# A change to a kernel

A Trainium2 kernel in Tile. Each change is traced through the code before it is run; then its result is given, and at the end why.

## The inputs

From the reference program:

~~~python
D_MODEL = 1024
BATCH = 1
SEQ = 256
DEPTH = 1
MIX_WIDTH = D_MODEL
GMLP_WIDTH = MIX_WIDTH // 2
RWKV_WIDTH = MIX_WIDTH - GMLP_WIDTH
HEAD_DIM = 64
GMLP_HEADS = GMLP_WIDTH // HEAD_DIM
RWKV_HEADS = RWKV_WIDTH // HEAD_DIM
CHUNK = 128
DECAY_LORA = 32
ICLR_LORA = 32
GATE_LORA = 96
RWKV_PROJ = 3 * RWKV_WIDTH + DECAY_LORA + ICLR_LORA + GATE_LORA
IN_WIDTH = 2 * GMLP_WIDTH + RWKV_PROJ
N_GROUPS = 4
EXPERTS_PER_GROUP = 8
N_EXPERTS = N_GROUPS * EXPERTS_PER_GROUP
TOP_K = 2
EXPERT_HIDDEN = 512
MOE_BLOCK = 128
RMS_EPS = 1e-6
LN_EPS = 1e-5
GN_EPS = 64e-5
DEPTH_2 = 2
N_HEADS = 16
HEAD_DIM_2 = D_MODEL // N_HEADS
D_FF = ((8 * D_MODEL // 3 + 127) // 128) * 128
CONV_WIDTH = 3
Q_BLOCK = 128
N_MIXERS = 2
N_MOD = 6
N_SB_LAYERS = (DEPTH_2 + 1) // 2
N_FOX_LAYERS = DEPTH_2 // 2
_drawn_inputs = setup_inputs
def setup_inputs(seed=0):
    out = dict(first_inputs(seed))
    for name, value in second_inputs(seed + 1).items():
        if name != "x":
            out[name + "_2"] = value
    return out
def setup_inputs(seed=0):
    import zlib
    import numpy as np
    out = dict(_drawn_inputs(seed))
    spreads = {}
    factors = {'ada_b': 3.933,
     'norm1_g': 2.835,
     'gmlp_ln_w': 6.356,
     'gmlp_ln_b': 8.0,
     'gmlp_bs': 2.789,
     'rwkv_w2': 5.931,
     'rwkv_k_k': 39.128,
     'rwkv_k_a': 4.669,
     'rwkv_gn_w': 6.802,
     'rwkv_gn_b': 47.864,
     'norm2_g': 3.02,
     'router_group_b': 8.0,
     'router_expert_b': 8.0,
     'g_mix_post_2': 2.745,
     'g_ffn_post_2': 2.895,
     'b_conv_2': 7.998}
    for name, (base, spread) in spreads.items():
        noise = np.random.default_rng([zlib.crc32(name.encode()), seed]).standard_normal(out[name].shape)
        drawn = base * np.exp(spread * noise) if base else spread * noise
        out[name] = __import__('jax').numpy.asarray(drawn.astype(out[name].dtype))
    for name, factor in factors.items():
        out[name] = (out[name] * factor).astype(out[name].dtype)
    return out
~~~

## The kernel

This version passes the check below. Parts that the changes do not touch are left out, as marked.

~~~python
import math
from contextlib import ExitStack
from functools import partial
from itertools import accumulate, chain, count
import numpy as np
import concourse.bass as bass
import concourse.tile as tile
from concourse import mybir
F32 = mybir.dt.float32
F32R = mybir.dt.float32r
BF16 = mybir.dt.bfloat16
I32 = mybir.dt.int32
AF = mybir.ActivationFunctionType
OP = mybir.AluOpType
PSUM = bass.MemoryType.PSUM
AX = mybir.AxisListType
D = 1024
S = 256
KT = 8
HD = 64
EPS = 1e-6
BIG = 6
MORE = 2
GROUPS = (range(0, 10), range(10, 16))
EARLY = {4: "em", 3: "ay", 11: "oo", 17: "xg"}
ORDER = (0, 1, 2, 5, 6, 7, 8, 9, 10, 3, 4, 11, 12, 13, 14, 15, 16, 17)
FILL_A = (0, 0, 2, 8, 0, 2)
FILL_P = (0, 4, 2)
FILL_E = 3
FILL = (((1, 1, 1, 1, 1, 2, 1, 0), 2, (1, 2, 1, 1, 1, 1, 1, 0) + (1,) * 10 + (0,) * 4, 3),
        ((0, 0, 0, 0, 1, 1, 0, 0), 2, (1,) * 4 + (0,) * 18, 0))
ENDV = (1, 2, 3, 4, 6, 7)
ENDO = (0, 2, 3, 7)
PREF = 2
PREL = 2
PREV = 3
ONACT = (1, 2, 3)
_E = mybir.EngineType
MAN = {_E.Activation, _E.DVE}
_N = dict(c=8, n1g=8, c2=8, bias=144, mu=14, a0=4, k_k=4, k_a=4, gn_w=4, gn_b=4, r_k=4, n2g=8, fng=8, mpre=16, fpre=16,
          mpost=16, fpost=16, gbs=8, b_fg=1, conv=176)
COLS = dict(zip(_N, accumulate(_N.values(), initial=0)))
NPAR = sum(_N.values())
def bcast_rows(ap, n=128):
    return bass.AP(tensor=ap.tensor, offset=ap.offset, ap=[[0, n]] + [list(x) for x in ap.ap])
def block(ctx, tc, A, out, dbg=None):
    nc = tc.nc
    PE, ACT, DVE, POOL, SP = nc.tensor, nc.scalar, nc.vector, nc.gpsimd, nc.sync
    const = ctx.enter_context(tc.tile_pool(name="const", bufs=1))
    ring = ctx.enter_context(tc.tile_pool(name="ring", bufs=6))
    slots = lambda p: partial(p.tile, tag="w")
    rings = [slots(ring)]
    bigp = ctx.enter_context(tc.tile_pool(name="big", bufs=BIG))
    def big8(name, shape, dt=F32):
        return bigp.tile(shape, dt, name=name, tag="w")
    split = []
    psum = ctx.enter_context(tc.tile_pool(name="psum", bufs=4, space=PSUM))
    def dump(name, ap):
        if dbg is not None:
            dbg(nc, name, ap)
    def pmm():
        return psum.tile([128, 512], F32, tag="mm", name="pmm")
    def pacc():
        return psum.tile([128, 512], F32, tag="acc", name="pacc")
    jp = const.tile([128, 128], F32, name="jp")
    POOL.iota(jp, pattern=[[1, 128]], base=0, channel_multiplier=-1, allow_small_or_imprecise_dtypes=True)
    ident = const.tile([128, 128], F32, name="ident")
    DVE.tensor_scalar(ident, jp, 0.0, None, op0=OP.is_equal)
    gte = const.tile([128, 2, 128], F32, name="gte")
    gt, ge = gte[:, 0, :], gte[:, 1, :]
    DVE.tensor_scalar(gt, jp, 0.0, None, op0=OP.is_gt)
    DVE.tensor_scalar(ge, jp, 0.0, None, op0=OP.is_ge)
    sel = const.tile([128, 1], F32, name="sel")
    DVE.tensor_tensor(sel, ident[:, 0:1], ident[:, 32:33], op=OP.add)
    DVE.tensor_tensor(sel, sel, ident[:, 64:65], op=OP.add)
    DVE.tensor_tensor(sel, sel, ident[:, 96:97], op=OP.add)
    par = const.tile([128, NPAR], F32, name="par")
    SP.dma_start(out=par, in_=A["par"])
    x_sb = const.tile([128, 2, D], F32, name="x_sb")
    for i in range(2):
        SP.dma_start(out=x_sb[:, i, :], in_=A["x"][0, 128 * i:128 * i + 128, :])
    def colr(key, n, o=0):
        return par[:, COLS[key] + o:COLS[key] + o + n]
    def col(key, i):
        return colr(key, 1, i)
    csil = const.tile([128, 8], F32, name="csil")
    ACT.activation(csil, colr("c2", 8), AF.Silu)
    cvec = [colr("c", 8), csil]
    wfr = const.tile([128, KT, 52], F32, name="wfr")
    wf, rw = wfr[:, :, 0:16], wfr[:, :, 16:52]
    rb = const.tile([128, 36], F32, name="rb")
    io8 = const.tile([128, 8], F32, name="io8")
    POOL.iota(io8, pattern=[[1, 8]], base=0, channel_multiplier=0, allow_small_or_imprecise_dtypes=True)
    slot = const.tile([128, 64], F32, name="slot")
    POOL.iota(slot, pattern=[[1, 64]], base=-1000, channel_multiplier=0, allow_small_or_imprecise_dtypes=True)
    ones = const.tile([128, 128], F32, name="ones")
    POOL.memset(ones, 1.0)
    def staging(shape, name):
        rings.append(rings.pop(0))
        return rings[-1](shape, F32, name=name)
    def load_cols(w, c0, n):
        t = staging([128, 8, 256], "wcols")
        SP.dma_start(out=t[:, :, 0:n], in_=w.rearrange("(k p) c -> p k c", p=128)[:, :, c0:c0 + n])
        return t
    def load_rows(w, r0, n=2):
        t = staging([128, 2, 1024], "wrows")
        SP.dma_start(out=t[:, 0:n, :], in_=w[r0:r0 + 128 * n, :].rearrange("(k p) c -> p k c", p=128))
        return t
    def load_runs(w, k, k0, n):
        t = staging([128, n, w.shape[1]], "wruns")
        SP.dma_start(out=t, in_=w.rearrange("(p k) c -> p k c", k=k)[:, k0:k0 + n, :])
        return t
    gate = []
    def split_w(src, ahead=False):
        sh = list(src.shape)
        n = sh[1] * sh[2]
        if ahead:
            hl = big8("hilo", [128, 2, 1024], F32R)
            hl = [hl[:, 0, :], hl[:, 1, :]]
        else:
            hl = [split[-1].tile([128, 1024], F32R, name="w" + t, tag=t) for t in ("hi", "lo")]
        hi, lo = (t[:, 0:n].rearrange("p (a b) -> p a b", a=sh[1]) for t in hl)
        with ExitStack() as behind:
            for i in gate:
                behind.enter_context(tc.issue_after(i))
            ACT.activation(hi, src, AF.Copy)
            (POOL if ahead else DVE).tensor_tensor(lo, src, hi.bitcast(F32), op=OP.subtract)
        return hi, lo
    gmp = ctx.enter_context(tc.tile_pool(name="gm", bufs=1))
    modc = const.tile([128, 18, 8], F32, name="modc")
    done = set()
    gv = [pmm]
    on_dve = []
    def modulation(w, which, m, r0, each=False):
        j = (r0 // 4) + m
        c = cvec[which]
        groups = lambda a: a.rearrange("p (a g j) -> p g a j", g=4, j=32)
        def products(p, lhsT, rhs, first, last):
            n = rhs.shape[1] // 4
            for g in range(4):
                PE.matmul(p[32 * g:32 * g + 32, 0:n].rearrange("p (a j) -> p a j", j=32), lhsT, groups(rhs)[:, g],
                          start=first, stop=last, skip_group_check=True)
        def columns(src, o):
            n = src.shape[1] // 32
            t = gmp.tile([128, 256], F32, name="gt")[:, 0:32 * n]
            DVE.transpose(out=t, in_=src)
            DVE.tensor_tensor(modc[:, j, o:o + n], t.rearrange("p (a i) -> p a i", i=32)[:, :, 0],
                              colr("bias", n, 8 * j + o), op=OP.add)
        cb = lambda kt: c[:, kt:kt + 1].to_broadcast([128, 32])
        if each:
            for q in range(4):
                wt = load_cols(w, 1024 * m + 256 * q, 256)
                p = pmm()
                for kt in range(KT):
                    products(p, cb(kt), wt[:, kt, :], kt == 0, kt == KT - 1)
# ... lines 156 to 158 left out
        else:
            dve = bool(on_dve)
            acc = on_dve[0].tile([128, 1024], F32, name="gm") if dve else gmp.tile([128, 256], F32, name="ga", bufs=2)
            for q in range(4):
                wt = load_rows(w[:, 1024 * m:1024 * m + 1024], 256 * q)
                if dve:
                    with ExitStack() as behind:
                        for i in gate:
                            behind.enter_context(tc.issue_after(i))
                        for kt in range(2 * q, 2 * q + 2):
                            if kt == 0:
                                DVE.tensor_scalar(acc, wt[:, 0, :], c[:, 0:1], None, op0=OP.mult)
                            else:
                                DVE.scalar_tensor_tensor(acc, wt[:, kt % 2, :], c[:, kt:kt + 1], acc, op0=OP.mult,
                                                         op1=OP.add)
                else:
                    p = gv[-1]()
                    for kt in range(2 * q, 2 * q + 2):
                        products(p, cb(kt), wt[:, kt % 2, :], kt == 2 * q, kt == 2 * q + 1)
                    if q == 0:
                        ACT.activation(acc, p[:, 0:256], AF.Copy)
                    else:
                        DVE.tensor_tensor(acc, p[:, 0:256], acc, op=OP.add)
                if q < 3:
# ... lines 183 to 192 left out
    def fill(n):
        for _ in range(n):
            next(mods, None)
    def need(*js):
        while not done.issuperset(js):
            next(mods)
    nrm = ctx.enter_context(tc.tile_pool(name="nrm", bufs=2))
    def rsqrt(v, name="rsq"):
        n = v.shape[1]
        sh = [v.shape[0], n]
        yt = nrm.tile([128, n], F32, name=name + "y", tag=f"rsy{n}")
        it = nrm.tile([128, n], I32, name=name + "i", tag=f"rsi{n}")
        ht = nrm.tile([128, n], F32, name=name + "h", tag=f"rsh{n}")
        tt = nrm.tile([128, n], F32, name=name + "t", tag=f"rst{n}")
# ... lines 207 to 210 left out
        for _ in range(3):
            if n <= 2:
# ... lines 213 to 215 left out
                for j in range(n):
                    c = slice(j, j + 1)
                    DVE.scalar_tensor_tensor(y[:, c], t[:, c], 1.5, y[:, c], op0=OP.add, op1=OP.mult)
            else:
                DVE.tensor_tensor(t, y, y, op=OP.mult)
                DVE.tensor_tensor(t, t, h, op=OP.mult)
                DVE.scalar_tensor_tensor(y, t, 1.5, y, op0=OP.add, op1=OP.mult)
        return y
    LNEXP = "natural_log_exp_and_others"
    epsc = const.tile([128, 1], F32, name="epsc")
    POOL.memset(epsc, EPS)
    def act_set(name):
        tc.keep_in_program_order(ACT.preload_act_table_set(name))
    def square_sum(src, ss):
        j = nrm.tile([128, D], BF16, name="sqj", bufs=1)[:, 0:src.shape[1]]
        ACT.activation(j, src, AF.Square, accum_out=ss)
    def logs(ss, h, b):
        y = nrm.tile([128, 1], F32, name="rsy", bufs=4)
        ACT.activation(y, ss, AF.Ln, scale=1.0 / D, bias=b)
        ACT.activation(y, y, AF.Exp, scale=-0.5)
        return y, h
    def newton(y, h):
        t, r = (nrm.tile([128, 1], F32, name="rs" + n, bufs=4) for n in "tr")
        DVE.scalar_tensor_tensor(t, y, h, y, op0=OP.mult, op1=OP.mult)
        DVE.scalar_tensor_tensor(r, t, 1.5, y, op0=OP.add, op1=OP.mult)
        return r
    def rstd(ss):
        h = nrm.tile([128, 1], F32, name="rsh", bufs=4)
        DVE.tensor_scalar(h, ss, -0.5 / D, -0.5 * EPS, op0=OP.mult, op1=OP.add)
        return newton(*logs(ss, h, epsc))
    class Rstd:
        def __init__(self):
            self.s = nrm.tile([128, 2], F32, name="ss2", bufs=4)
            self.b, self.hb, self.h = (nrm.tile([128, 1], F32, name="rs" + n, bufs=4) for n in ("b", "hb", "h"))
        def square(self, n, src):
            square_sum(src, self.s[:, n:n + 1])
        def first(self):
            DVE.tensor_scalar(self.b, self.s[:, 0:1], 1.0 / D, EPS, op0=OP.mult, op1=OP.add)
            DVE.tensor_scalar(self.hb, self.s[:, 0:1], -0.5 / D, -0.5 * EPS, op0=OP.mult, op1=OP.add)
        def second(self):
            DVE.scalar_tensor_tensor(self.h, self.s[:, 1:2], -0.5 / D, self.hb, op0=OP.mult, op1=OP.add)
            self.y = logs(self.s[:, 1:2], self.h, self.b)
        def end(self):
            return newton(*self.y)
    def rstd_x(i):
        ss = nrm.tile([128, 1], F32, name="ssx", bufs=4)
        square_sum(x_sb[:, i, :], ss)
        return rstd(ss)
    def norm_T(G, SH, hi, lo):
        dg = [nrm.tile([128, 128], F32, name="dg") for _ in range(2)]
        for i in range(2):
            DVE.tensor_scalar(dg[i], ident, rstd_x(i), None, op0=OP.mult)
        def turn(kt):
            p = pmm()
            for i in range(2):
                PE.matmul(p[:, 128 * i:128 * i + 128], x_sb[:, i, 128 * kt:128 * kt + 128], dg[i], start=i == 0,
                          stop=i == 1, skip_group_check=True)
            ACT.activation(hi[:, kt, :], p[:, 0:256], AF.Identity, scale=G[:, kt:kt + 1], bias=SH[:, kt:kt + 1])
            f = nrm.tile([128, S], F32, name="hf")
            DVE.tensor_scalar(f, p[:, 0:256], G[:, kt:kt + 1], SH[:, kt:kt + 1], op0=OP.mult, op1=OP.add)
            DVE.tensor_tensor(lo[:, kt, :], f, hi[:, kt, :].bitcast(F32), op=OP.subtract)
        return turn
    def flip(src, dg, d, G, SH, hi, lo, banks):
        ps = {}
        def turn(i, *kts):
            for kt in kts:
                p = ps[i, kt] = banks[kt % len(banks)]()[:, 0:128]
                PE.matmul(p, src[:, i, 128 * kt:128 * kt + 128], dg[i], start=True, stop=True)
                h = ACT.activation(hi[:, kt, 128 * i:128 * i + 128], p, AF.Identity, scale=G[:, kt:kt + 1],
                                   bias=SH[:, kt:kt + 1])
            return h
        def rest(i, *kts):
            for kt in kts:
                ts = slice(128 * i, 128 * i + 128)
                p = ps[i, kt]
                f = nrm.tile([128, S], F32, name="hf", bufs=2)[:, 0:128]
                if kt % 2 and i:
                    ACT.activation(f, p, AF.Identity, scale=G[:, kt:kt + 1], bias=SH[:, kt:kt + 1])
                else:
                    DVE.tensor_scalar(f, p, G[:, kt:kt + 1], SH[:, kt:kt + 1], op0=OP.mult, op1=OP.add)
                e = POOL if kt % 2 else DVE
                l = e.tensor_tensor(lo[:, kt, ts], f, hi[:, kt, ts].bitcast(F32), op=OP.subtract)
            return l
        def both(kt):
# ... lines 300 to 304 left out
            f = nrm.tile([128, S], F32, name="hf", bufs=2)
            if kt in ONACT:
                ACT.activation(f, p[:, 0:S], AF.Identity, scale=G[:, kt:kt + 1], bias=SH[:, kt:kt + 1])
            else:
                DVE.tensor_scalar(f, p[:, 0:S], G[:, kt:kt + 1], SH[:, kt:kt + 1], op0=OP.mult, op1=OP.add)
            e = POOL if kt % 2 else DVE
            return h, e.tensor_tensor(lo[:, kt, :], f, hi[:, kt, :].bitcast(F32), op=OP.subtract)
        if len(banks) > 1:
            hl = [both(kt) for kt in range(KT)]
            h, d = hl[7][0], hl[6][1]
        else:
            turn(0, 0), rest(0, 0)
            for kt in range(1, 4):
# ... lines 318 to 326 left out
    def mm3(p, a, b, first, last):
        PE.matmul(p, a[0], b[0], start=first, stop=False, skip_group_check=True)
        PE.matmul(p, a[0], b[1], start=False, stop=False, skip_group_check=True)
        PE.matmul(p, a[1], b[0], start=False, stop=last, skip_group_check=True)
    def rows_ahead(w, n):
        def pieces():
            for k2 in range(4):
                wt = load_rows(w, 256 * k2)
                for a in range(2):
                    yield split_w(wt[:, a:a + 1, :], ahead=2 * k2 + a < n)
        it = pieces()
        return chain([next(it) for _ in range(n)], it)
    def bcast_cols(dst, c):
        for n in range(2):
            p = pmm()
            for a in range(4):
                PE.matmul(p[:, 128 * a:128 * a + 128], c[:, 4 * n + a:4 * n + a + 1].to_broadcast([128, 128]), ident,
                          start=a == 0, stop=a == 3, skip_group_check=True)
            ACT.activation(dst[:, 512 * n:512 * n + 512], p, AF.Copy)
    with ExitStack() as c1:
        pool = c1.enter_context(tc.tile_pool(name="blk1", bufs=1))
        split.append(c1.enter_context(tc.tile_pool(name="split1", bufs=2)))
        act_set(LNEXP)
        G1 = const.tile([128, 8], F32, name="G1")
# ... lines 351 to 353 left out
        def qf(name):
            return pool.tile([128, 1032], F32, name=name, tag="q", bufs=11)
        def qt(name):
            return qf(name)[:, 0:1024].rearrange("p (a b) -> p a b", a=4)
# ... lines 358 to 360 left out
        omu = pool.tile([128, 14], F32, name="omu")
        DVE.tensor_scalar(omu, colr("mu", 14), -1.0, 1.0, op0=OP.mult, op1=OP.add)
        oka = pool.tile([128, 4], F32, name="oka")
        DVE.tensor_scalar(oka, colr("k_a", 4), -1.0, 1.0, op0=OP.mult, op1=OP.add)
        tI = pool.tile([128, 128], I32, name="tI")
        sI = pool.tile([128, 128], I32, name="sI")
        POOL.iota(tI, pattern=[[0, 128]], base=0, channel_multiplier=1)
        POOL.iota(sI, pattern=[[1, 128]], base=0, channel_multiplier=0)
        off = pool.tile([128, 6, 128], F32, name="off")
        offT = pool.tile([128, 128], F32, name="offT")
        mq = pool.tile([128, 128], F32, name="mq")
# ... lines 372 to 381 left out
        EH = math.exp(-0.5)
        cmx = pool.tile([128, 129], F32, name="cmx")
# ... lines 384 to 386 left out
        hsel = pool.tile([128, 4, 8], F32, name="hsel")
        DVE.memset(hsel, 0.0)
        bones = pool.tile([128, 128], F32, name="bones")
# ... lines 390 to 394 left out
        hselT = pool.tile([8, 4, 128], F32, name="hselT")
# ... lines 396 to 403 left out
        def rows(k2):
            for f in first:
                next(f)
            return load_rows(w_in[:, 0:1024], 256 * k2)
        def head(k2):
            for f in first:
                next(f)
            c = slice(2 * k2, 2 * k2 + 2)
            DVE.scalar_tensor_tensor(G1[:, c], modc[:, 1, c], 1.0, colr("n1g", 8)[:, c], op0=OP.add, op1=OP.mult)
            turn(2 * k2), turn(2 * k2 + 1)
        def products(kt, w):
            hi, lo = split_w(w[:, kt % 2:kt % 2 + 1, :])
            for i in range(2):
                ts = slice(128 * i, 128 * i + 128)
                for n in range(2):
                    ns = slice(512 * n, 512 * n + 512)
                    mm3(zp[i][n], (hh[:, kt, ts], hl[:, kt, ts]), (hi[:, 0, ns], lo[:, 0, ns]), kt == 0, kt == 7)
# ... lines 421 to 445 left out
        w2a = pool.tile([128, 512], F32, name="w2a", tag="tmp2", bufs=3)[0:33]
        SP.dma_start(out=w2a[0:32, :], in_=A["rwkv_w2"][0])
        SP.dma_start(out=w2a[32:33, :], in_=A["rwkv_w0"])
        a2t = pool.tile([128, 512], F32, name="a2t", tag="tmp2", bufs=3)[0:64]
        SP.dma_start(out=a2t[32:64, :], in_=A["rwkv_a2"][0])
        g2t = pool.tile([128, 512], F32, name="g2t", tag="tmp2", bufs=3)[0:96]
        SP.dma_start(out=g2t, in_=A["rwkv_g2"][0])
        def proj_T(c0, n, ms, sink):
            wt = load_cols(w_in, c0, n)
            b = 0
            for w in ms:
                hi, lo = split_w(wt[:, :, b:b + w])
                b += w
                p = pmm()
                for kt in range(KT):
                    mm3(p[0:w, 0:S], (hi[:, kt, :], lo[:, kt, :]), (hh[:, kt, :], hl[:, kt, :]),
                        kt == 0, kt == KT - 1)
                sink(p)
        def mix(dst, p, w, mi):
            ACT.activation(dst, p[0:w, 0:S], AF.Copy, scale=omu[0:w, mi:mi + 1])
            DVE.scalar_tensor_tensor(dst[:, 1:S], p[0:w, 0:S - 1], colr("mu", 1, mi)[0:w], dst[:, 1:S],
                                     op0=OP.mult, op1=OP.add)
        zl = pool.tile([64, S], F32, name="zl")
        zg = pool.tile([96, S], F32, name="zg")
        lor = [(zl, 64, 12), (zg, 96, 13)]
        proj_T(2560, 160, [64, 96], lambda p: mix(lor[0][0], p, *lor.pop(0)[1:]))
        def three(dst, c0, mi):
            n = [0]
            def sink(p):
                mix(dst[:, n[0], :], p, 128, mi + n[0])
                n[0] += 1
            for c in range(2):
                proj_T(c0 + 256 * c, 256, [128, 128], sink)
        kT = qt("kT")
        three(kT, 1536, 4)
        twx = pool.tile([33, S], F32, name="twx")
# ... lines 482 to 510 left out
        lsc = pool.tile([128, 4], F32, name="lsc")
# ... lines 512 to 514 left out
        for q in range(4):
            sq = pool.tile([128, S], F32, name="sq", tag="tmp1", bufs=3)
            ACT.activation(sq, kT[:, q, :], AF.Square, scale=col("k_k", q))
            for i in range(2):
                PE.matmul(rn[:, 8 * i:8 * i + 8], sq[:, 128 * i:128 * i + 128], hsel[:, q, :],
                          start=q == 0 and i == 0, stop=q == 3, skip_group_check=True)
        rv = pool.tile([128, 16], F32, name="rv")
        DVE.tensor_scalar(rv, rn[:, 0:16], 1e-24, None, op0=OP.max)
# ... lines 523 to 530 left out
        for i in range(2):
            bst = pool.tile([128, 6], F32, name="bst", bufs=2)
            bag = pool.tile([128, 2], F32, name="bag", bufs=2)
            DVE.bn_stats(bst, vg[:, i, :])
            DVE.bn_aggr(bag, bst)
            lv = pool.tile([128, 1], F32, name="lv", bufs=2)
# ... lines 537 to 552 left out
        rnT = pool.tile([8, S], F32, name="rnT")
# ... lines 554 to 557 left out
        AR = b8("AR").rearrange("p (q c x) t -> p q c x t", q=4, c=2)
        Bt, Kt, km = qt("Bt"), qt("Kt"), qt("km")
        b8h = lambda n: b8(n).rearrange("p (h c) t -> p h (c t)", h=8)
        BP, KP = b8h("BP"), b8h("KP")
# ... lines 562 to 565 left out
        for q in range(4):
            p = pmm()
            PE.matmul(p[:, 0:S], hselT[:, q, :], rnT, start=True, stop=True)
            kk = pool.tile([128, S], F32, name="kk", tag="tmp1", bufs=3)
# ... lines 570 to 595 left out
        V = tok(qt("V"), 2)
# ... lines 597 to 601 left out
        BK = tok(qt("BK"), 2)
# ... lines 603 to 607 left out
        NT, RB, XT = b8("NT"), b8("RB"), b8("XT")
        pm = [pacc(), pacc()]
        py = [pacc(), pacc()]
# ... lines 611 to 625 left out
        for q in range(4):
            fill(FILL_A[1])
            for e in range(2):
# ... lines 629 to 634 left out
                ma = pool.tile([128, 2, 2, 128], F32, name="ma", tag="tmp2", bufs=3)
# ... lines 636 to 646 left out
        Y, W = b8("Y"), b8("W")
# ... lines 648 to 650 left out
        def products(g, lhsT, rhs):
            p = pmm()
            for sl in range(4):
                PE.matmul(p[:, 128 * sl:128 * sl + 128], lhsT[:, 4 * g + sl, :],
                          rhs if len(rhs.shape) == 2 else rhs[:, 4 * g + sl, :], start=sl == 0, stop=sl == 3,
                          skip_group_check=True)
            return v4(p)
        flat = lambda a: a.rearrange("p c t -> p (c t)")
        def turn_blocks(g):
            DVE.transpose(out=flat(Y[:, G4[g]]), in_=flat(XT[:, G4[g]]))
# ... lines 661 to 672 left out
        WC = pool.tile([128, 16, 32], F32, name="WC", tag="tmp2", bufs=3)
        def blocks(p, o, lhsT, rhs):
            for sl in range(16):
                PE.matmul(p[o:o + 32, 32 * sl:32 * sl + 32], lhsT[:, sl, :], rhs[:, sl, :], start=sl == 0, stop=sl == 15,
                          skip_group_check=True)
# ... lines 678 to 706 left out
        def project_out(kt):
            p = pmm()
            for i in range(2):
                src = ug if kt < 4 else yb
                PE.transpose(p[:, 128 * i:128 * i + 128], src[:, i, 128 * (kt % 4):128 * (kt % 4) + 128], ident)
            if kt < 4:
                ACT.activation(yh[:, kt, :], p[:, 0:S], AF.Copy)
                DVE.tensor_tensor(yl[:, kt, :], p[:, 0:S], yh[:, kt, :].bitcast(F32), op=OP.subtract)
            else:
                q = kt - 4
                yf = pool.tile([128, S], F32, name="yf", tag="tmp1", bufs=3)
# ... lines 718 to 729 left out
        U = tok(qt("U"), 2)
        st = pool.tile([128, 8, 64], F32, name="st")
        POOL.memset(st, 0.0)
        ysq2 = tok(qt("ysq"), 16)
        for c in range(2):
# ... lines 735 to 758 left out
            for h in range(8):
                o = slice(64 * h, 64 * h + 64)
                PE.matmul(p[:, o], RB[:, 8 * c + h, :], U[:, c, o], start=h == 0, stop=c == 0 and h == 7, skip_group_check=True)
            if c:
                for q in range(4):
# ... lines 764 to 767 left out
        for i in range(2):
            y3 = yb[:, i, :].rearrange("p (h v) -> p h v", v=64)
            s1 = pool.tile([128, 8], F32, name="s1", bufs=2)
# ... lines 771 to 775 left out
            s2 = pool.tile([128, 8], F32, name="s2", bufs=2)
# ... lines 777 to 800 left out
    with ExitStack() as c2:
        pool = c2.enter_context(tc.tile_pool(name="blk2", bufs=1, reuse_waits="tile"))
        G2 = pool.tile([128, 8], F32, name="G2")
        DVE.scalar_tensor_tensor(G2, modc[:, 4, :], 1.0, colr("n2g", 8), op0=OP.add, op1=OP.mult)
        big = lambda n: pool.tile([128, D], F32, name=n, tag="big", bufs=1)
# ... lines 806 to 812 left out
        xT = pool.tile([128, KT, S], F32, name="xT", tag="xg", bufs=2)
        for kt in range(KT):
# ... lines 815 to 817 left out
            if kt % 2:
                ACT.activation(xT[:, kt, :], p[:, 0:S], AF.Copy)
            else:
                DVE.tensor_copy(xT[:, kt, :], p[:, 0:S])
        pl = pmm()
        for i in range(2):
            for kt in range(KT):
                PE.matmul(pl[:, 64 * i:64 * i + 36], xT[:, kt, 128 * i:128 * i + 128], rw[:, kt, :],
                          start=i == 0 and kt == 0, stop=kt == KT - 1, skip_group_check=True)
        r = [rstd_x(i) for i in range(2)]
        need(5)
        need(6, 7)
        L = pool.tile([128, 2, 36], F32, name="L")
        for i in range(2):
            DVE.scalar_tensor_tensor(L[:, i, :], pl[:, 64 * i:64 * i + 36], r[i], rb, op0=OP.mult, op1=OP.add)
        t8 = lambda n, k=8: pool.tile([128, 2, k], F32, name="r_" + n)
        bb = lambda a, k: a.to_broadcast([128, 2, k])
        def first_max(v, k, n):
            m = t8(n + "m", 1)
            DVE.tensor_reduce(m, v, axis=AX.X, op=OP.max)
            c = t8(n + "c", k)
            DVE.tensor_tensor(c, v, bb(m, k), op=OP.is_equal)
            DVE.scalar_tensor_tensor(c, c, -64.0, io8[:, None, 0:k].to_broadcast([128, 2, k]), op0=OP.mult, op1=OP.add)
            f = t8(n + "f", 1)
            DVE.tensor_reduce(f, c, axis=AX.X, op=OP.min)
            o = t8(n + "o", k)
            DVE.tensor_tensor(o, c, bb(f, k), op=OP.is_equal)
            return m, o
# ... lines 846 to 852 left out
        pr = pool.tile([128, 2, 8, 4], F32, name="pr")
# ... lines 854 to 874 left out
        M = pool.tile([128, 2, 32], F32, name="M")
        Wt = pool.tile([128, 2, 32], F32, name="Wt")
# ... lines 877 to 888 left out
        most = pool.tile([128, 1], F32, name="most")
        DVE.tensor_reduce(most, pc[:, 0:32], axis=AX.X, op=OP.max)
        mosti = pool.tile([128, 1], I32, name="mosti")
        DVE.tensor_copy(mosti, most)
        pos = pool.tile([128, 2, 32], F32, name="pos")
# ... lines 894 to 896 left out
        vI = pool.tile([128, 24], I32, name="vI")
# ... lines 898 to 900 left out
        rowm = pool.tile([128, 24], F32, name="rowm")
        DVE.tensor_scalar(rowm[:, 0:16], vI[:, 0:16], 7.0, None, op0=OP.is_le)
        vge = pool.tile([128, 16], F32, name="vge")
# ... lines 904 to 906 left out
        GS = pool.tile([128, 16], F32, name="GS")
        p = pmm()
        for n, c in enumerate((G2, S2)):
            cm = pool.tile([128, 8, 16], F32, name="cm", bufs=2)
# ... lines 911 to 916 left out
        xh = pool.tile([128, 2, D], F32R, name="xh")
        xl = pool.tile([128, 2, D], F32R, name="xl")
# ... lines 919 to 925 left out
        more = c2.enter_context(tc.tile_pool(name="more", bufs=MORE, reuse_waits="tile"))
        gu_runs = lambda j: [partial(load_runs, w[2 * j + a], KT, 4 * n, 4) for w in (wg, wu) for n in range(2) for a in range(2)]
        dn_runs = lambda j: [partial(load_runs, wd[2 * j + a], 4, 2 * f2, 2) for f2 in range(2) for a in range(2)]
        later = iter([f for g in GROUPS for j in [*g, None] for f in
                      (gu_runs(j) if j is not None else []) + (dn_runs((g[-1] if j is None else j - 1)) if j != g[0] else [])])
        kept = [slots(pl) for pl in [bigp] * 4 + [ring] * 6 + [bigp] * (BIG - 4) + [more] * MORE]
        first = [next(later) for _ in ORDER]
        ahead = [None] * len(first)
        rest = iter(kept)
        for j in ORDER:
            rings[:] = [partial(pool.tile, tag=EARLY[j], bufs=1 + (EARLY[j] == "xg")) if j in EARLY else next(rest)]
            ahead[j] = first[j]()
        rings[:] = kept
        taken = count()
        def staged_moe():
            k = next(taken)
            t = next(later, None) if k not in EARLY else None
            if t:
                ahead.append(t())
            return ahead.pop(0)
        def crowded():
            tmp = lambda n, shape, tag, b, dt=F32: pool.tile(shape, dt, name=n, tag=tag, bufs=b)
            xo, yo = (tmp(n, [128, KT, 256], "xg", 2) for n in ("xo", "yo"))
            yo = yo.rearrange("p a b -> p (a b)").rearrange("p (i c) -> p i c", i=2)
            Do = tmp("Do", [128, 2, 256], "D4", 2, F32R)
            Dt = ac2[0].rearrange("p (b s) -> p b s", b=2)
            sl2, aco = (tmp(n, [128, 256], "DT", 2) for n in ("sl2", "aco"))
            gup = tmp("gup", [128, 2, KT, 128], "oo", 1)
            gup, dn, to = [gup[:, 0], gup[:, 1]], yf2, hT2[0]
            n_most = nc.values_load(mosti[0:1, 0:1], min_val=0, max_val=S)
            with tc.If(n_most > 64):
                with tc.tile_pool(name="over", bufs=1) as op_, tc.For_i(0, 32) as e:
                    pe_ = op_.tile([128, 2, 1], F32, name="pe_")
                    we_ = op_.tile([128, 2, 1], F32, name="we_")
# ... lines 960 to 973 left out
                    wo = op_.tile([128, 2, 1], F32, name="wo")
# ... lines 975 to 984 left out
                    for b in range(2):
                        bs = slice(128 * b, 128 * b + 128)
                        ao = [pmm(), pmm()]
                        for f in range(4):
                            fs = slice(128 * f, 128 * f + 128)
                            pgu = pmm()
                            for m, (w, t) in enumerate(zip((wg, wu), gup)):
                                SP.dma_start(out=t, in_=w[bass.ds(e, 1), :, fs].rearrange("a (p k) c -> p (a k) c", k=KT))
                                for kt in range(KT):
                                    PE.matmul(pgu[:, 128 * m:128 * m + 128], t[:, kt, :], xo[:, kt, bs], start=kt == 0 and m == 0,
                                              stop=kt == KT - 1, skip_group_check=True)
                            for n in range(2):
                                SP.dma_start(out=dn[n], in_=wd[bass.ds(e, 1), fs, 512 * n:512 * n + 512].rearrange("a p c -> (a p) c"))
                            ACT.activation(aco[:, 0:128], pgu[:, 0:128], AF.Silu)
                            DVE.tensor_tensor(aco[:, 0:128], aco[:, 0:128], pgu[:, 128:256], op=OP.mult)
                            for n in range(2):
                                PE.matmul(ao[n], aco[:, 0:128], dn[n], start=f == 0, stop=f == 3)
                        for n in range(2):
                            ACT.activation(yo[:, b, 512 * n:512 * n + 512], ao[n], AF.Copy, scale=wo[:, b, :])
                    for i in range(2):
                        for n in range(2):
                            ns = slice(512 * n, 512 * n + 512)
                            p = pmm()
                            for b in range(2):
                                PE.matmul(p, Dt[:, b, 128 * i:128 * i + 128], yo[:, b, ns], start=b == 0, stop=b == 1)
                            DVE.tensor_tensor(to, p, ga2[:, ns], op=OP.mult)
                            DVE.tensor_tensor(x_sb[:, i, ns], x_sb[:, i, ns], to, op=OP.add)
        em = pool.tile([128, 4, 512], F32, name="em")
        ay = pool.tile([128, 4, 512], F32, name="ay")
        fnb = em[:, 0:2, :].rearrange("p a b -> p (a b)")
        hT2, ac2, yf2 = ([t[:, j + a, :] for a in range(2)] for t, j in ((em, 2), (ay, 0), (ay, 2)))
        yp = [[pacc() for _ in range(2)] for _ in range(2)]
        S_ = {}
        lc = lambda e: slice(64 * (e % 4), 64 * (e % 4) + 64)
        fp = lambda t: t.rearrange("s (p f) -> s f p", f=4)
        def gather(quad):
            D4 = pool.tile([128, 2, 4, 64], F32R, name="D4", bufs=2)
            for i in range(2):
                DVE.tensor_tensor(D4[:, i], pos[:, i, 4 * quad:4 * quad + 4, None].to_broadcast([128, 4, 64]),
                                  slot[:, None, :].to_broadcast([128, 4, 64]), op=OP.is_equal)
            xg = pool.tile([128, KT, 256], F32, name="xg", bufs=2)
            for kt in range(KT):
                p = pmm()
                n = 0
                for i in range(2):
                    for hx in (xh, xl):
                        PE.matmul(p[:, 0:256], hx[:, i, 128 * kt:128 * kt + 128],
                                  D4[:, i].rearrange("p e s -> p (e s)"), start=n == 0, stop=n == 3)
                        n += 1
                if kt % 2:
                    ACT.activation(xg[:, kt, :], p[:, 0:256], AF.Identity, scale=G2r[:, kt:kt + 1], bias=S2r[:, kt:kt + 1])
                else:
                    DVE.tensor_scalar(xg[:, kt, :], p[:, 0:256], G2r[:, kt:kt + 1], S2r[:, kt:kt + 1], op0=OP.mult, op1=OP.add)
            S_["quad", quad] = D4, xg
        def widen(j):
            xg = S_["quad", j // 2][1]
            p = pmm()
            for n in range(2):
                wt = [staged_moe() for a in range(2)]
                for k in range(4):
                    kt = 4 * n + k
                    for a in range(2):
                        PE.matmul(p[64 * a:64 * a + 64, :], xg[:, kt, lc(2 * j + a)], wt[a][:, k, :], start=kt == 0,
                                  stop=kt == KT - 1, skip_group_check=True)
            return p
        def gated(j, p):
            a4 = ac2[j % 2].rearrange("s (f p) -> s f p", f=4)
            ACT.activation(a4, fp(p), AF.Silu)
            if j == 15:
                act_set(LNEXP)
            return a4
        def turned(j):
            p = pmm()
            for f in range(4):
                PE.transpose(p[:, 128 * f:128 * f + 128], ac2[j % 2][:, 128 * f:128 * f + 128], ident)
            hT = hT2[j % 2].rearrange("p (f s) -> p f s", f=4)
            ACT.activation(hT, p.rearrange("p (f s) -> p f s", f=4), AF.Copy)
        def places(j):
            D4 = S_["quad", j // 2][0]
            pr_ = j % 2
            Dp = [D4[:, i, 2 * pr_:2 * pr_ + 2, :].rearrange("p e s -> p (e s)").bitcast(F32) for i in range(2)]
            p = pmm()
            for i in range(2):
                PE.transpose(p[:, 128 * i:128 * i + 128], Dp[i], ident)
            DT = pool.tile([128, S], F32R, name="DT", bufs=2)
            ACT.activation(DT, p[:, 0:S], AF.Copy)
            p = pmm()
            for i in range(2):
                PE.matmul(p[:, 0:2], Dp[i], Wt[:, i, 2 * j:2 * j + 2], start=i == 0, stop=i == 1)
            wsl = pool.tile([128, 1], F32, name="wsl", bufs=2)
            for a in range(2):
                DVE.tensor_copy(wsl[64 * a:64 * a + 64], p[64 * a:64 * a + 64, a:a + 1])
            S_["pair", j] = DT, wsl
        def narrow(j):
            wsl = S_["pair", j][1]
            hT = hT2[j % 2].rearrange("p (f s) -> p f s", f=4)
            pd = [pmm(), pmm()]
            for f2 in range(2):
                wt = [staged_moe() for a in range(2)]
                for b in range(2):
                    f = 2 * f2 + b
                    for n in range(2):
                        for a in range(2):
                            PE.matmul(pd[n][64 * a:64 * a + 64, :], hT[:, f, 64 * a:64 * a + 64],
                                      wt[a][:, b, 512 * n:512 * n + 512], start=f == 0, stop=f == 3,
                                      skip_group_check=True)
            o = pool.tile([128, 2, D], F32R, name="o", tag="oo")
            oh, ol = o[:, 0, :], o[:, 1, :]
            for n in range(2):
                ns = slice(512 * n, 512 * n + 512)
                yf = yf2[n]
                DVE.scalar_tensor_tensor(yf, pd[n], wsl, ga2[:, ns], op0=OP.mult, op1=OP.mult)
                ACT.activation(oh[:, ns], yf, AF.Copy)
                DVE.tensor_tensor(ol[:, ns], yf, oh[:, ns].bitcast(F32), op=OP.subtract)
            S_["out", j] = oh, ol
        def scatter(j):
            DT = S_["pair", j][0]
            oh, ol = S_["out", j]
            for n in range(2):
                ns = slice(512 * n, 512 * n + 512)
                for i in range(2):
                    PE.matmul(yp[i][n], DT[:, 128 * i:128 * i + 128], oh[:, ns], start=j == 0, stop=False,
                              skip_group_check=True)
                    PE.matmul(yp[i][n], DT[:, 128 * i:128 * i + 128], ol[:, ns], start=False, stop=j == 15,
                              skip_group_check=True)
            if j == 12:
                for i in range(2):
                    for n in range(2):
                        PE.matmul(yp[i][n], ident, x_sb[:, i, 512 * n:512 * n + 512], start=False, stop=False,
                                  skip_group_check=True)
                bcast_cols(fnb, colr("fng", 8))
        for g in GROUPS:
            with tc.manual_schedule(engines={_E.PE}):
                before, done2 = None, None
                for j in [*g, None]:
                    if j is not None:
                        if j % 2 == 0:
                            gather(j // 2)
                        a4 = gated(j, widen(j))
                    if before is not None:
                        turned(before)
                    if done2 is not None:
                        scatter(done2)
                    if before is not None:
                        places(before)
                    if j is not None:
                        DVE.tensor_tensor(a4, a4, fp(widen(j)), op=OP.mult)
                    if j == 0:
                        ga2 = big("ga2")
                        bcast_cols(ga2, modc[:, 5, :])
                    if before is not None:
                        narrow(before)
                    done2, before = before, j
                scatter(g[-1])
            if g[0] == 0:
                crowded()
        rings[:] = [slots(ring)]
        rows = rows_ahead(A["w_qkv_2"][0][:, 2048:3072], PREL)
        dump("x2", x_sb)
        tf = big8("tf", [128, 2, D])
        sx, st = ([nrm.tile([128, 4], F32, name=n, bufs=2) for _ in range(2)] for n in ("ssx4", "sst4"))
        dg = [nrm.tile([128, 128], F32, name="dg") for _ in range(2)]
        hs = [nrm.tile([128, 1], F32, name="rsh", bufs=4) for _ in range(2)]
        halves = [slice(0, 512), slice(512, 1024)]
        with tc.manual_schedule(engines=MAN):
            for i in range(2):
                for n, ns in enumerate(halves):
                    DVE.tensor_tensor(tf[:, i, ns], yp[i][n], fnb[:, ns], op=OP.mult)
            for i in range(2):
                for n, ns in enumerate(halves):
                    square_sum(yp[i][n], sx[i][:, n:n + 1])
                    square_sum(tf[:, i, ns], st[i][:, n:n + 1])
                DVE.tensor_tensor(sx[i][:, 2:3], sx[i][:, 0:1], sx[i][:, 1:2], op=OP.add)
                DVE.tensor_scalar(sx[i][:, 3:4], sx[i][:, 2:3], EPS / D, EPS * EPS, op0=OP.mult, op1=OP.add)
                DVE.scalar_tensor_tensor(st[i][:, 2:3], st[i][:, 0:1], 1.0 / D, sx[i][:, 3:4], op0=OP.mult, op1=OP.add)
                DVE.tensor_scalar(st[i][:, 3:4], st[i][:, 2:3], -0.5, None, op0=OP.mult)
                DVE.scalar_tensor_tensor(hs[i], st[i][:, 1:2], -0.5 / D, st[i][:, 3:4], op0=OP.mult, op1=OP.add)
                q = newton(*logs(st[i][:, 1:2], hs[i], st[i][:, 2:3]))
                d = DVE.tensor_scalar(dg[i], ident, q, None, op0=OP.mult)
        hh, hl = (big8(n, [128, KT, S], F32R) for n in ("hh", "hl"))
        need(6, 7)
        gc = const.tile([128, 8], F32, name="gc0")
        DVE.scalar_tensor_tensor(gc, modc[:, 7, :], 1.0, colr("mpre", 8), op0=OP.add, op1=OP.mult)
        with tc.manual_schedule(engines=MAN):
            flip(tf, dg, d, gc, modc[:, 6, :], hh, hl, (pmm,))
        fill(FILL_E)
        r3 = [rstd(s4[:, 2:3]) for s4 in sx]
    with ExitStack() as c3:
        pool = c3.enter_context(tc.tile_pool(name="blk3", bufs=1))
        split.append(c3.enter_context(tc.tile_pool(name="split3", bufs=4)))
        lt = pool.tile([128, 128], F32R, name="lt")
        DVE.tensor_scalar(lt, jp, 0.0, None, op0=OP.is_lt)
        one = pool.tile([128, 128], F32R, name="one")
        DVE.tensor_copy(one, ones)
        def mask(ly):
            t = pool.tile([128, 384], F32, name="mask")
            DVE.memset(t, 0.0)
            for b in (0, 2):
                DVE.tensor_scalar(t[:, 128 * b:128 * b + 128], jp, 0.0, -1e30, op0=(OP.is_le, OP.is_gt)[ly], op1=OP.mult)
            return t
        kz = [pool.tile([128, 2, S], F32, name=f"kz{i}") for i in range(2)]
        kq = [pool.tile([128, 2, S], F32, name=f"kq{i}") for i in range(2)]
        for t in kz:
            POOL.memset(t, 0.0)
        XR = [slice(64, 65), slice(0, 1)]
        E2 = [slice(0, 64), slice(64, 128)]
        diag = lambda a: a.rearrange("p (b t) -> p b t", b=3)[:, 0:3:2, :]
        gt2 = gt[:, None, :].to_broadcast([128, 2, 128])
        def half(acc, i, *todo):
            ts = slice(128 * i, 128 * i + 128)
            for n in range(2):
                ns = slice(512 * n, 512 * n + 512)
                for a, w, first, last in todo:
                    mm3(acc[i][n], (a[0][:, ts], a[1][:, ts]), (w[0][:, 0, ns], w[1][:, 0, ns]), first, last)
        def act_stationary(rows, lh, acc, ends):
            todo = []
            for kt, w in enumerate(rows):
                todo.append(((lh[0][:, kt, :], lh[1][:, kt, :]), w, kt == 0, kt == 7))
                if kt in ends:
                    for i in range(2):
                        half(acc, i, *todo)
                    todo = []
        def post(ly, acc, gb, G=None, SH=None, hi=None, lo=None, banks=(pmm,)):
            t = big8("pt", [128, 2, D])
            half_ = [slice(0, 512), slice(512, 1024)]
            dg, r = [None] * 2, [None] * 2
            ra, rx = ([Rstd() for _ in range(2)] for _ in range(2))
            def gain(i, n):
                DVE.tensor_tensor(t[:, i, half_[n]], acc[i][n], gb[:, half_[n]], op=OP.mult)
            def add(i, n):
                r[i] = r[i] or ra[i].end()
                xs = x_sb[:, i, half_[n]]
                DVE.scalar_tensor_tensor(xs, t[:, i, half_[n]], r[i], xs, op0=OP.mult, op1=OP.add)
            def again(i):
                for n in range(2):
                    rx[i].square(n, x_sb[:, i, half_[n]])
            def diag(i):
                dg[i] = nrm.tile([128, 128], F32, name="dg")
                return DVE.tensor_scalar(dg[i], ident, rx[i].end(), None, op0=OP.mult)
            if G is None:
                for i in range(2):
                    for n in range(2):
                        ra[i].square(n, acc[i][n])
                        gain(i, n)
                    ra[i].first(), ra[i].second(), add(i, 0), add(i, 1)
                return
            with tc.manual_schedule(engines=MAN):
                ra[0].square(0, acc[0][0]), ra[0].first(), gain(0, 0)
                ra[0].square(1, acc[0][1]), ra[0].second(), add(0, 0), gain(0, 1), add(0, 1)
                ra[1].square(0, acc[1][0]), again(0), ra[1].first(), rx[0].first(), rx[0].second(), gain(1, 0)
                ra[1].square(1, acc[1][1]), ra[1].second(), diag(0), add(1, 0), gain(1, 1), add(1, 1)
                again(1), rx[1].first(), rx[1].second()
                fill(FILL[ly][1 if len(banks) > 1 else 3])
                d = diag(1)
                flip(x_sb, dg, d, G, SH, hi, lo, banks)
        gc = pool.tile([128, 4, 8], F32, name="gc", bufs=2)
        hT2 = lambda n: big8(n, [128, KT, S], F32R)
        for i in range(2):
            DVE.tensor_scalar(x_sb[:, i, :], tf[:, i, :], r3[i], None, op0=OP.mult)
        dump("x3", x_sb)
        for ly in range(2):
            md = lambda m: modc[:, 6 + 6 * ly + m, :]
            wq = A["w_qkv_2"][ly]
            cc = colr("conv", 88, 88 * ly)
            gb = [pool.tile([128, D], F32, name=f"gb{i}", bufs=1) for i in range(2)]
            if ly == 1:
                wfh = pool.tile([128, KT, 16], F32R, name="wfh")
                wfl = pool.tile([128, KT, 16], F32R, name="wfl")
                ACT.activation(wfh, wf, AF.Copy)
                DVE.tensor_tensor(wfl, wf, wfh.bitcast(F32), op=OP.subtract)
                p = pmm()
                for kt in range(KT):
                    mm3(p[0:16, 0:S], (wfh[:, kt, :], wfl[:, kt, :]), (hh[:, kt, :], hl[:, kt, :]), kt == 0, kt == KT - 1)
                lf = pool.tile([16, S], F32, name="lf")
                la = pool.tile([16, S], F32, name="la")
                bf = colr("b_fg", 1)[0:16]
                DVE.tensor_scalar(lf, p[0:16, 0:S], bf, 0.0, op0=OP.add, op1=OP.min)
                ACT.activation(la, p[0:16, 0:S], AF.Abs, bias=bf)
                ACT.activation(la, la, AF.Exp, scale=-1.0)
                ACT.activation(la, la, AF.Ln, bias=1.0)
                DVE.tensor_tensor(lf, lf, la, op=OP.subtract)
                lft = pool.tile([128, 2, 16], F32, name="lft")
# ... lines 1267 to 1270 left out
                cum = pool.tile([128, 2, 16], F32, name="cum")
# ... lines 1272 to 1276 left out
                nc16 = pool.tile([16, S], F32, name="nc16")
# ... lines 1278 to 1297 left out
            wide = lambda n, dt=F32, tag=None: pool.tile([128, 2, 384], dt, name=n, tag=tag or n, bufs=2)
            blocks3 = lambda a: a.rearrange("p e (b t) -> p e b t", b=3)
            staged = {}
            def project(pq):
# ... lines 1302 to 1305 left out
                for n in "qk":
# ... lines 1307 to 1313 left out
                    elif ly == 0:
                        mv = kq[pq % 2][:, 0, :]
                        ACT.activation(mv, p[:, 0:S], AF.Copy, scale=HD ** -0.5)
                    else:
                        mv = kq[pq % 2]
                        for e in range(2):
# ... lines 1320 to 1322 left out
            def stick_scores(pq, z1, mv):
# ... lines 1324 to 1329 left out
                lm = pool.tile([128, D], F32, name="gm")[:, 0:768].rearrange("p (e b) -> p e b", e=2)
# ... lines 1331 to 1361 left out
            def forget_scores(pq, z1, mv):
# ... lines 1363 to 1368 left out
                for e in range(2):
                    h = 2 * pq + e
                    nm = pool.tile([128, 2], F32, name="nm", bufs=4)
                    sm = pool.tile([128, 2], F32, name="sm", bufs=4)
# ... lines 1373 to 1382 left out
            def forget_weights(pp):
                at = wide("at", tag="hi")
                at = [at[:, e, :] for e in range(2)]
                for e in range(2):
                    pa = pacc()
                    for b in range(3):
                        PE.transpose(pa[:, 128 * b:128 * b + 128], pp[e][:, 128 * b:128 * b + 128], ident)
                    ACT.activation(at[e], pa[:, 0:384], AF.Copy)
                return at
# ... lines 1392 to 1426 left out
            def down(i, *fs):
                for f in fs:
                    if len(late[f]) == 2:
                        late[f] = (late[f][0], split_w(late[f][1]), f == 0, f == 21)
                half(acc, i, *[late[f] for f in fs])
            for f2 in range(11):
# ... lines 1433 to 1435 left out
                for b in range(2):
# ... lines 1437 to 1439 left out
                    for wt in (wgt, wut):
                        p = pmm()
                        hi, lo = pre.pop(0) if pre else split_w(wt[:, :, o])
                        for kt in range(KT):
                            mm3(p[:, 0:S], (hi[:, kt, :], lo[:, kt, :]), (hh[:, kt, :], hl[:, kt, :]), kt == 0, kt == KT - 1)
                        pgu.append(p)
                    g, u = pgu
                    cv = pool.tile([128, S], F32, name="cv", bufs=3)
# ... lines 1448 to 1454 left out
                    ah = pool.tile([128, S], F32R, name="ah", bufs=3)
                    al = pool.tile([128, S], F32R, name="al", bufs=3)
# ... lines 1457 to 1476 left out
            if ly == 0:
                need(12, 13)
                gc = pool.tile([128, 4, 8], F32, name="gc", bufs=2)
                DVE.scalar_tensor_tensor(gc[:, 0, :], modc[:, 13, :], 1.0, colr("mpre", 8, 8), op0=OP.add, op1=OP.mult)
                hh, hl = hT2("hh"), hT2("hl")
                post(ly, acc, gb[1], gc[:, 0, :], modc[:, 12, :], hh, hl)
            else:
                post(ly, acc, gb[1])
            dump(f"xf{ly}", x_sb)
# ... lines 1486 to 1489 left out
_INS = ['x', 'ada_w', 'w_in', 'gmlp_ln_w', 'gmlp_ln_b', 'gmlp_ws', 'rwkv_w0', 'rwkv_w2', 'rwkv_a2',
# ... lines 1491 to 1508 left out
def kernel(**inputs):
# ... lines 1510 to 1514 left out
    for name, a in lay_out(inputs).items():
        arrays[f"in_{name}_dram"] = a
        aps[name] = nc.dram_tensor(f"in_{name}_dram", a.shape, mybir.dt.from_np(a.dtype), kind="ExternalInput").ap()
    out = nc.dram_tensor("out_0_dram", (1, S, D), F32, kind="ExternalOutput").ap()
# ... lines 1519 to 1523 left out
~~~

## The check

Each version is built for the chip and then run in the instruction-level simulator with its race detector on. The run must end, and the outputs must be finite and agree with the reference within bounds. A version can fail by a data race, a semaphore race, a deadlock, NaN or inf, wrong values, a read of memory that it has not written, or a refusal by the build. The simulator fills memory that was never written with NaN and refuses most reads of bytes that still belong to an earlier tile. Tile gives a tile its slot at its first write; tiles of one tag take their slots in the order in which the code first writes them, while other ready work may be reordered; a deadlock over slots is found when the kernel is built.

## Change 1, to the kernel above

~~~diff
--- before.py
+++ after.py
@@ -22,7 +22,7 @@
 BIG = 6
 MORE = 2
 GROUPS = (range(0, 10), range(10, 16))
-EARLY = {4: "em", 3: "ay", 11: "oo", 17: "xg"}
+EARLY = {4: "em", 3: "ay", 11: "oo", 12: "xg"}
 ORDER = (0, 1, 2, 5, 6, 7, 8, 9, 10, 3, 4, 11, 12, 13, 14, 15, 16, 17)
 FILL_A = (0, 0, 2, 8, 0, 2)
 FILL_P = (0, 4, 2)
@@ -1116,23 +1116,27 @@
         for g in GROUPS:
             with tc.manual_schedule(engines={_E.PE}):
                 before, done2 = None, None
+                if g[0] == 0:
+                    gather(0)
                 for j in [*g, None]:
                     if j is not None:
-                        if j % 2 == 0:
-                            gather(j // 2)
                         a4 = gated(j, widen(j))
-                    if before is not None:
-                        turned(before)
+                        if before is not None:
+                            turned(before)
                     if done2 is not None:
                         scatter(done2)
                     if before is not None:
                         places(before)
                     if j is not None:
                         DVE.tensor_tensor(a4, a4, fp(widen(j)), op=OP.mult)
+                    else:
+                        turned(before)
                     if j == 0:
                         ga2 = big("ga2")
                         bcast_cols(ga2, modc[:, 5, :])
                     if before is not None:
+                        if j is not None and j % 2 and j < 15:
+                            gather((j + 1) // 2)
                         narrow(before)
                     done2, before = before, j
                 scatter(g[-1])
~~~

### Trace

1. The diff, hunk by hunk.
 - `EARLY`: key 17 becomes 12 for tag `"xg"`; this moves one staged weight piece and shifts which slots of `kept` the later pieces take.
 - New `if g[0] == 0: gather(0)` ahead of the loop: tags `D4` and `xg` (2 bufs each) and PSUM `mm`.
 - `gather(j // 2)` at even `j` is removed.
 - `turned(before)` stays early for a real `j`, and for `j` None moves after `places(before)`: `hT2`, `ac2`, `mm`.
 - New `gather((j + 1) // 2)` at odd `j < 15`, before `narrow(before)`.

2. Does the new `EARLY` key keep the piece count? `ORDER` has 18 entries and four are early, leaving 14; `kept` is 4+6+2+2 = 14. Piece 12 is `[128, 4, 512]`, 8 KiB per partition, the same as `xg` `[128, 8, 256]`. In `staged_moe`, `if k not in EARLY` now skips the refill at k = 12 and refills at 17. Pieces 13, 14, ..., 17 take `kept[9]` to `kept[13]`, and the refill at k = 13 rotates to `kept[9]`, the very slot piece 13 leaves. The count closes.

3. Which pieces are eaten when? `gu_runs` gives 8 pieces and `dn_runs` 4: 0-7 for j=0, 8-15 for j=1, 16-19 for narrow(0). At j=1 the second `widen(1)` pops 12-15, before `gather(1)`. Tag `xg` is first written in the order xT, piece 12, quad 0, quad 1. Quad 0 takes xT's slot after the router's matmuls; quad 1 needs piece 12 or quad 0 gone, and the second `widen(1)`, the last reader of both, precedes it in PE order. With key 17 piece 17 would have held its `xg` slot until narrow(0); key 12 frees it at the second `widen(1)`.

4. Is every quad present when read? gather(0) is before the loop; j=1 makes quad 1, j=3 quad 2, j=5 quad 3, j=7 quad 4, j=9 quad 5, j=11 quad 6, j=13 quad 7; j=15 makes none. `widen(10)` finds `S_["quad", 5]` from the first group. Each key exists before its read.

5. D4 reuse, middle trip: at j=3, `gather(2)` needs a `D4` slot. Quad 0's last reader is `places(1)`, called at j=2, so it is free; its `xg` was last read by the second `widen(1)`. Both slots are available in PE order.

6. The moved `turned`: for j None in the first group the order is scatter(8), places(9), turned(9), narrow(9). `turned(9)` reads `ac2[1]`, completed by the multiply at j=9, and writes `hT2[1]`, which narrow(9) reads afterwards. Nothing between overwrites `ac2[1]`, since no `gated` runs on that trip. That part is in order.

7. Group boundary. `GROUPS` is 0-9 and 10-15, and `if g[0] == 0: crowded()` sits between. At j=9, `j % 2 and j < 15` holds, so `gather(5)` writes quad 5's `xg` and `D4` in the first group, whereas its readers `widen(10)` and `widen(11)` lie in the second. What does `crowded` ask for? `xo, yo = (tmp(n, [128, KT, 256], "xg", 2) ...)`: two tiles of the two-slot tag, plus `Do` in `D4`. `Do` can take quad 4's slot, last read by `places(9)`.

8. Can `xo` and `yo` both be placed? Quad 4's `xg` is released by the second `widen(9)`, giving one slot. Quad 5's slot is held until the second `widen(11)`. Inside the For_i body both are live at once: `xo[:, kt, bs]` feeds the gate matmuls while `yo[:, b, ...]` is written in the same `b` loop and b=1 reads `xo` again. So one of them must have quad 5's slot. (Lines 960-984, partly left out, hold the writes of `xo`.)

9. Could the scheduler run `widen(11)` ahead of the `If`? PE is in manual order in the second group: widen(10) twice, then at j=11 widen(11), `turned(10)`, `places(10)`, second widen(11). `turned(10)` reads `ac2[0]`, written by `gated(10)` and its multiply. `crowded` uses that buffer: `Dt = ac2[0].rearrange(...)`, read by `PE.matmul(p, Dt[:, b, ...])` within the `If`. So gated(10)'s write must follow the whole block, which is scheduled as one unit. The ring is: block needs quad 5's slot, slot needs second widen(11), that needs turned(10), that needs gated(10), that needs the block. No order breaks it.

10. Does the runtime condition `n_most > 64` spare it? Slots are allotted when the kernel is built, whichever branch runs, so no.

11. Rest of the second group: j=15 adds no gather, and quads 6 and 7 each follow the release of the quad two earlier. Nothing further appears.

12. Forecast: steps 7-9 give a slot cycle between quad 5's `xg` and `crowded`'s pair of tiles, certain on every schedule, and found when the kernel is built. It is a deadlock.

Verdict before the run: it deadlocks (chance of passing: 4 in 100).

### Result

The version deadlocked.

~~~text
DeadlockException: Deadlock detected!
Tile xo_4278 (needed by I-4298, BassTileConditionalBlock from kernel.py::956) is waiting for a slot of tag 'xg' of pool 'blk2' (bufs=2); only 1 of that tag's slots is held (by xg_4129), but this control-flow block can't start until as many are free as its body uses.
Tile wruns_4618 (needed by I-4619, InstDMACopy from kernel.py::111) is waiting for a slot of tag 'w' of pool 'ring' (bufs=6); all of that tag's slots are held by wruns_4062, wruns_4064, wruns_4101, wruns_4103, wruns_4113, wruns_4115.
Tile wruns_4656 (needed by I-4657, InstDMACopy from kernel.py::111) is waiting for a slot of tag 'w' of pool 'big' (bufs=6); all of that tag's slots are held by wruns_4180, wruns_4182, wruns_4238, wruns_4240, wruns_4250, wruns_4252.
Tile wruns_4670 (needed by I-4671, InstDMACopy from kernel.py::111) is waiting for a slot of tag 'w' of pool 'more' (bufs=2); all of that tag's slots are held by wruns_4192, wruns_4194.
If the tiles on a line above must be live at the same time, raise bufs= for their tag or give some of them another tag.
  line 1523, in kernel: with _tile.TileContext(nc) as tc, ExitStack() as ctx:
~~~

## Trying a fix

Steps 7 to 9 found it: `xo_4278` needs both `xg` slots free for the `If` block, while `xg_4129` is quad 5's tile from `gather(5)` at j=9. The three `w` lines fit refills queued behind it. Each group must gather only its own quads, leaving `crowded` none.

~~~diff
--- before.py
+++ after.py
@@ -1117,6 +1117,5 @@
             with tc.manual_schedule(engines={_E.PE}):
                 before, done2 = None, None
-                if g[0] == 0:
-                    gather(0)
+                gather(g[0] // 2)
                 for j in [*g, None]:
                     if j is not None:
@@ -1136,5 +1135,5 @@
                         bcast_cols(ga2, modc[:, 5, :])
                     if before is not None:
-                        if j is not None and j % 2 and j < 15:
+                        if j is not None and j % 2 and j + 1 in g:
                             gather((j + 1) // 2)
                         narrow(before)
~~~

At j=9, `10 in g` is false, so quad 4's `xg` ends with the second `widen(9)` and both slots can be free for `crowded`. `gather(10 // 2)` follows the block and precedes `widen(10)`; 11 and 13 make quads 6 and 7, and 15 makes none. Piece counts stay the same. The risk is a fault hidden behind the first, in PSUM `mm` or the shifted staging slots; the recount of both finds none. Chance of passing: 91 in 100.

The patched version passed the check.

The run confirms that the cycle over `xg` is gone and that no second fault stops this check; the version was not run on a chip. It cures the fault. Both hunks ran together, so neither is proven alone. Quad 5's gather loses its place ahead of `narrow(8)`; the other early gathers and key 12 remain. "Each group must gather only its own quads" holds while `xg` has two slots and `crowded` needs both.

## Why change 1 failed

The deciding rule is in the message: a control-flow block "can't start until as many are free as its body uses". For `xg` that is every slot of the tag, so no quad whose last reader must wait for the block may already hold one. Before the change, `gather(j // 2)` at j=10 stood after `crowded()`, which kept quad 5 out of the block's way.

On a chip. The build stops while the instructions are being ordered, so no program exists and nothing reaches a chip.

The trace in hindsight. Steps 7 and 8 decided it, and step 9 closes the ring. Both hold: the message names the tag and the block, and the patched version, which only moves quad 5's gather past `crowded()`, passes. The link through `ac2[0]` in step 9 is read from the code; the message prints the slot but not that link. Step 8 marked the left-out lines for the writes of `xo`; the message names `xo_4278`.

To carry over. When a tile's first write is moved earlier across a conditional block, add the slots of its tag that the block's body needs to those still held by tiles that the body does not use and whose last readers must wait for the block; the sum must not exceed the tag's `bufs`.
